# A change to a kernel

A Trainium2 kernel in Tile. Each change is traced through the code before it is run; then its result is given, and at the end why.

## The inputs

From the reference program:

~~~python
D_MODEL = 1024
BATCH = 1
SEQ = 1024
DEPTH = 1
DEC_BATCH = 1
DEC_SEQ = 1024
PAST_LEN = 128
D_CONV = D_MODEL
CONV_WIDTH = 3
GLA_HEADS = 4
GLA_DK = D_MODEL // 2
GLA_DV = D_MODEL
HEAD_K = GLA_DK // GLA_HEADS
HEAD_V = GLA_DV // GLA_HEADS
GATE_RANK = 16
GATE_TEMP = 16.0
CHUNK = 64
EPS = 1e-6
SPLIT_SIZES = (D_CONV, D_CONV, D_CONV, D_CONV,
               GLA_DK, GLA_DK, GLA_DV, GLA_DV,
               GATE_RANK, GATE_RANK,
               D_MODEL, D_MODEL)
N_IN = sum(SPLIT_SIZES)
kernel_name = 'hybrid_conv_gla_bidir_encoder'
_drawn_inputs = setup_inputs
def setup_inputs(seed: int = 0) -> dict:
    key = jax.random.key(seed)
    ks = jax.random.split(key, 24)
    f32 = jnp.float32
    nrm = lambda k, shape, s: jax.random.normal(k, shape, f32) * s
    return {
        'x_prompt': nrm(ks[0], (BATCH, SEQ, D_MODEL), 1.0),
        'x_sample': nrm(ks[1], (DEC_BATCH, DEC_SEQ, D_MODEL), 1.0),
        'c_prompt': nrm(ks[2], (BATCH, D_MODEL), 1.0),
        'c_sample': nrm(ks[3], (DEC_BATCH, D_MODEL), 1.0),
        'w_ada': nrm(ks[4], (DEPTH, D_MODEL, 3 * D_MODEL), 0.5 * D_MODEL ** -0.5),
        'b_ada': nrm(ks[5], (DEPTH, 3 * D_MODEL), 0.02),
        'norm_g': 1.0 + nrm(ks[6], (DEPTH, D_MODEL), 0.02),
        'w_in': nrm(ks[7], (DEPTH, D_MODEL, N_IN), D_MODEL ** -0.5),
        'conv_w': nrm(ks[8], (DEPTH, CONV_WIDTH, D_CONV), CONV_WIDTH ** -0.5),
        'conv_b': nrm(ks[9], (DEPTH, D_CONV), 0.02),
        'w_gate_f': nrm(ks[10], (DEPTH, GATE_RANK, GLA_DK), GATE_RANK ** -0.5),
        'b_gate_f': 1.0 + nrm(ks[11], (DEPTH, GLA_DK), 0.5),
        'w_gate_b': nrm(ks[12], (DEPTH, GATE_RANK, GLA_DK), GATE_RANK ** -0.5),
        'b_gate_b': 1.0 + nrm(ks[13], (DEPTH, GLA_DK), 0.5),
        'gla_norm_g': 1.0 + nrm(ks[14], (DEPTH, GLA_DV), 0.02),
        'w_a_out': nrm(ks[15], (DEPTH, D_CONV, D_MODEL), D_CONV ** -0.5),
        'w_b_out': nrm(ks[16], (DEPTH, GLA_DV, D_MODEL), GLA_DV ** -0.5),
        'w_out': nrm(ks[17], (DEPTH, D_MODEL, D_MODEL), D_MODEL ** -0.5),
        'final_norm_g': 1.0 + nrm(ks[18], (D_MODEL,), 0.02),
    }
def setup_inputs(seed=0):
    import zlib
    import numpy as np
    out = dict(_drawn_inputs(seed))
    spreads = {}
    factors = {'b_ada': 3.341,
     'norm_g': 7.175,
     'conv_b': 64.0,
     'w_gate_b': 28.408,
     'gla_norm_g': 64.0,
     'final_norm_g': 8.321,
     'w_gate_f': 8.0,
     'b_gate_f': 8.0,
     'b_gate_b': 8.0,
     'w_b_out': 2.79}
    for name, (base, spread) in spreads.items():
        noise = np.random.default_rng([zlib.crc32(name.encode()), seed]).standard_normal(out[name].shape)
        drawn = base * np.exp(spread * noise) if base else spread * noise
        out[name] = __import__('jax').numpy.asarray(drawn.astype(out[name].dtype))
    for name, factor in factors.items():
        out[name] = (out[name] * factor).astype(out[name].dtype)
    return out
~~~

## The kernel

This version passes the check below.

~~~python
from contextlib import ExitStack
from itertools import chain
import numpy as np
import concourse.bass as bass
import concourse.tile as tile
from concourse import mybir
from concourse.masks import make_identity
from concourse._compat import with_exitstack
F32 = mybir.dt.float32
F32R = mybir.dt.float32r
U8 = mybir.dt.uint8
AF = mybir.ActivationFunctionType
ALU = mybir.AluOpType
P = 128
D = 1024
KT = D // P
L = 1024
TB = L // P
HALF = 512
NH = 4
DV = 256
RANK = 16
EPS = 1e-6
LEVELS = (1, 2, 4, 8, 16, 32, 64)
MASKED = (1, 2, 4, 8, 16)
DEEP = 41.0
W_AB, W_AC, W_AX, W_AZ, W_Q, W_K, W_V, W_BZ, W_MA, W_MB, W_A, W_B, W_ADA, W_GATE = (
    0, 8, 16, 24, 32, 36, 40, 48, 56, 64, 72, 80, 88, 104)
NTILES = 112
NBIG, NSMALL, NW, NRAW = 10, 8, 2, 3
V_C, V_NG, V_CB, V_GG, V_CW, V_BF, V_BB, V_ADA = 0, 16, 24, 32, 40, 64, 68, 72
NVEC = 96
def sub_ap(t, off, dims):
    a = t[:, :] if len(t.shape) == 2 else t[:, :, :]
    return bass.AP(a.tensor, a.offset + off, [list(a.ap[0])] + [list(x) for x in dims])
@with_exitstack
def encoder_kernel(ctx, tc, x_p, x_s, x_t, weights, w_lr, w_gate, w_out, vectors, b_gate, final_norm_g, masks, y_p, y_s):
    nc = tc.nc
    xs = [x_p[0], x_s[0]]
    ys = [y_p[0], y_s[0]]
    w_out = w_out[0]
    const = ctx.enter_context(tc.tile_pool(name="const", bufs=1))
    sb = ctx.enter_context(tc.tile_pool(name="sb", bufs=1))
    psd = ctx.enter_context(tc.tile_pool(name="psd", bufs=4, space=bass.MemoryType.PSUM))
    psl = ctx.enter_context(tc.tile_pool(name="psl", bufs=2, space=bass.MemoryType.PSUM))
    psm = ctx.enter_context(tc.tile_pool(name="psm", bufs=2, space=bass.MemoryType.PSUM))
    dram = ctx.enter_context(tc.tile_pool(name="dram", bufs=1, space=bass.MemoryType.DRAM))
    def big(name, dtype=F32, shape=(P, 2, L)):
        return sb.tile(list(shape), dtype, name=name, tag="big", bufs=NBIG)
    def small(name, dtype=F32, shape=(P, L)):
        return sb.tile(list(shape), dtype, name=name, tag="small", bufs=NSMALL)
    def dense_ps():
        return psd.tile([P, HALF], F32, name="ps")
    def level_ps():
        return psl.tile([P, HALF], F32, name="pl")
    def misc_ps():
        return psm.tile([P, HALF], F32, name="pm")
    ident = const.tile([P, P], F32, name="ident")
    make_identity(nc, ident)
    vecs = const.tile([P, NVEC], F32, name="vecs")
    mod = const.tile([P, KT, 2, 2], F32, name="mod")
    s1 = const.tile([P, KT, 2], F32, name="s1")
    nbg = const.tile([P, 8], F32, name="nbg")
    consts = const.tile([P, 8], F32, name="consts")
    mhalf, eps = consts[:, :4], consts[:, 4:5]
    nc.vector.memset(mhalf, -0.5)
    nc.vector.memset(eps, EPS)
    ones = const.tile([P, P], F32R, name="ones")
    nc.vector.tensor_scalar(out=ones, in0=ident, scalar1=0.0, scalar2=1.0, op0=ALU.mult, op1=ALU.add)
    scs = const.tile([P, KT, 4], F32R, name="scs")
    sv = const.tile([5, 2, P], F32, name="sv")
    mk = const.tile([P, len(MASKED), P], U8, name="mk")
    hh = sb.tile([P, KT, L], F32R, name="hh")
    hl = sb.tile([P, KT, L], F32R, name="hl")
    ta_d = [dram.tile([KT, P, L], F32, name=f"ta_d{s}") for s in range(2)]
    ob_d = [dram.tile([KT, P, L], F32, name=f"ob_d{s}") for s in range(2)]
    mg_d = [dram.tile([P, KT, L], F32, name=f"mg_d{s}") for s in range(2)]
    r1_d = dram.tile([P, L], F32, name="r1_d")
    gb_d = dram.tile([2, P, D], F32, name="gb_d")
    def staged(src, shape=(P, L), queue=lambda load: None):
        raw = sb.tile(list(shape), F32, name="raw", tag="raw", bufs=NRAW)
        queue(nc.sync.dma_start(out=raw, in_=src))
        return raw
    def split(hi, lo, raw, engine):
        high = nc.scalar.copy(out=hi, in_=raw)
        engine.tensor_sub(out=lo, in0=raw, in1=hi.bitcast(F32))
        return high
    def load_w(i, shape=(KT, P), w=None, **kw):
        with tc.high_priority(offset=30):
            if w is None:
                w = sb.tile([P, 2, *shape], F32R, name="w", tag="w", bufs=NW)
            raw = staged(weights[i].rearrange("p (k c) -> p k c", c=shape[1]), (P, *shape), **kw)
            split(w[:, 0], w[:, 1], raw, nc.vector)
        return w[:, 0], w[:, 1]
    def product(out, terms, first=True, last=True):
        n = len(terms)
        for i, ((ahi, alo), (bhi, blo)) in enumerate(terms):
            nc.tensor.matmul(out, ahi, bhi, start=(first and i == 0), stop=False)
            nc.tensor.matmul(out, ahi, blo, start=False, stop=False)
            nc.tensor.matmul(out, alo, bhi, start=False, stop=(last and i == n - 1))
    def mm3(out, lhs, rhs, ks=range(KT), first=True, last=True):
        product(out, [(lhs(k), rhs(k)) for k in ks], first, last)
    def h_act(k, sl):
        return hh[:, k, sl], hl[:, k, sl]
    def halves(i, use, act=h_act, w=None):
        hi, lo = w or load_w(i)
        for t in range(2):
            sl = slice(t * HALF, (t + 1) * HALF)
            ps = dense_ps()
            for ks in (range(KT // 2), range(KT // 2, KT)):
                mm3(ps, lambda k: (hi[:, k, :], lo[:, k, :]), lambda k: act(k, sl), ks=ks,
                    first=(ks[0] == 0), last=(ks[0] > 0))
                if ks[0]:
                    use(ps, sl)
                yield
    def run(steps):
        for _ in steps:
            pass
    def rms_scale(ss, n, width, name):
        r = sb.tile([P, n], F32, name=name, bufs=2)
        nc.gpsimd.tensor_scalar(out=r, in0=ss, scalar1=1.0 / width, scalar2=EPS,
                                op0=ALU.mult, op1=ALU.add)
        nc.gpsimd.tensor_tensor(out=r, in0=r, in1=mhalf[:, :n], op=ALU.pow)
        return r
    def over_features(parts, out, first=True, last=True):
        for i, x in enumerate(parts):
            for t in range(2):
                nc.tensor.matmul(out(t), ones if x.dtype == F32R else ones.bitcast(F32), x[:, t * HALF:(t + 1) * HALF],
                                 start=(first and i == 0), stop=(last and i == len(parts) - 1))
    def token_scale(sums, out, tmp):
        for t in range(2):
            y, m = out[:, t * HALF:(t + 1) * HALF], tmp[:, t * HALF:(t + 1) * HALF]
            nc.scalar.activation(out=y, in_=sums[t], func=AF.Abs_reciprocal_sqrt, scale=1.0 / D, bias=eps)
            nc.scalar.activation(out=m, in_=y, func=AF.Square, scale=1.0 / 32.0)
            nc.vector.scalar_tensor_tensor(out=m, in0=sums[t], scalar=D * EPS, in1=m, op0=ALU.add, op1=ALU.mult)
            nc.vector.scalar_tensor_tensor(out=y, in0=m, scalar=3.0, in1=y, op0=ALU.subtract, op1=ALU.mult)
    def scale(s, f, x, r):
        nc.vector.scalar_tensor_tensor(out=x, in0=x, scalar=s1[:, f, s:s + 1], in1=r, op0=ALU.mult, op1=ALU.mult)
    def shift(s, f, x, sl):
        by = mod[:, f, 0, s:s + 1]
        nc.scalar.activation(out=hh[:, f, sl], in_=x, func=AF.Identity, bias=by)
        nc.vector.scalar_tensor_tensor(out=hl[:, f, sl], in0=x, scalar=by, in1=hh.bitcast(F32)[:, f, sl],
                                       op0=ALU.add, op1=ALU.subtract)
    order = []
    def after(later, sooner):
        tc.add_manual_dep(later.ins, sooner.ins.name, mybir.DependencyInfo(
            mybir.DependencyClass.NoSync, mybir.DependencyReason.DATA), reason="order")
    def queue(load):
        if order:
            after(load, order[-1])
        order.append(load)
    def ada(i, engines, queue=lambda load: None, silu=None):
        ps = misc_ps()
        for kg in range(2):
            raw = small("araw", shape=(P, 4, 2 * P))
            queue(nc.sync.dma_start(out=raw, in_=weights[i + kg].rearrange("p (k c) -> p k c", c=2 * P)))
            w = big("wa", F32R, (P, 2, 4, 2 * P))
            high = split(w[:, 0], w[:, 1], raw, engines[kg])
            if i + kg == W_ADA:
                after(high, silu)
            for k in range(4):
                for part in range(2):
                    nc.tensor.matmul(ps[:4, :2 * P], scs[:, 4 * kg + k, :], w[:, part, k, :],
                                     start=(kg + k + part == 0), stop=(kg * k * part == 3))
        return ps[:4, :2 * P], raw[:4, 0, :]
    def start():
        rows = small("rows", shape=(NVEC, P))
        queue(nc.sync.dma_start(out=rows, in_=vectors))
        vps = misc_ps()
        nc.tensor.transpose(out=vps[:, :NVEC], in_=rows, identity=ident[:NVEC, :NVEC])
        nc.vector.tensor_copy(out=vecs, in_=vps[:, :NVEC])
        nc.vector.tensor_scalar_mul(out=vecs[:, V_NG:V_NG + KT], in0=vecs[:, V_NG:V_NG + KT], scalar1=-0.5)
        nc.vector.tensor_scalar_mul(out=nbg, in0=vecs[:, V_BF:V_BF + 8], scalar1=-1.0 / 16.0)
        sc = sb.tile([P, 2, KT], F32, name="sc")
        silu = nc.scalar.activation(out=sc.rearrange("p s k -> p (s k)"), in_=vps[:, V_C:V_C + 16], func=AF.Sigmoid)
        nc.gpsimd.tensor_mul(out=sc.rearrange("p s k -> p (s k)"), in0=sc.rearrange("p s k -> p (s k)"),
                             in1=vecs[:, V_C:V_C + 16])
        sct = sc.rearrange("p s k -> p k s")
        nc.gpsimd.tensor_copy(out=scs[:, :, 0:2], in_=sct)
        nc.gpsimd.tensor_sub(out=scs[:, :, 2:4], in0=sct, in1=scs.bitcast(F32)[:, :, 0:2])
        sel = sb.tile([4, 2], F32, name="sel")
        nc.scalar.activation(out=consts[:, 5:6], in_=sc[:, 0, :1], func=AF.Abs_reciprocal_sqrt, bias=eps)
        nc.vector.tensor_add(out=sel, in0=ident[:4, 0:2], in1=ident[:4, 2:4])
        xT = [big("xT") for _ in range(KT // 2)]
        sums = [level_ps(), level_ps()]
        adds = []
        def tokens(i):
            sq = big("sq")
            for b in range(2):
                queue(nc.sync.dma_start(out=xT[i][:, b, :], in_=x_t[0, 2 * i + b]))
                nc.scalar.activation(out=sq[:, b, :], in_=xT[i][:, b, :], func=AF.Square)
            last = i == KT // 2 - 1
            if not last:
                adds.append(nc.vector.tensor_add(out=sq[:, 0, :], in0=sq[:, 0, :], in1=sq[:, 1, :]))
            over_features([sq[:, b, :] for b in range(1 + last)], lambda t: sums[t], i == 0, last)
        def feature(f):
            ps, mrow = ada(W_ADA + 2 * f, (nc.gpsimd if f == 1 else nc.vector, nc.gpsimd), queue, silu)
            yield
            if f == 0:
                after(nc.vector.tensor_copy(out=mrow, in_=ps), adds[-1])
            else:
                nc.scalar.copy(out=mrow, in_=ps)
            tp = misc_ps()
            for j in range(2):
                nc.tensor.matmul(tp[:, 2 * j:2 * j + 2], mrow[:, j * P:(j + 1) * P], sel, start=True, stop=True)
            nc.vector.tensor_tensor(out=mod[:, f], in0=tp[:, :4].rearrange("p (j s) -> p j s", s=2),
                                    in1=sub_ap(vecs, V_ADA + f, [[KT, 2], [0, 2]]), op=ALU.add)
            nc.vector.tensor_scalar(out=s1[:, f, :], in0=mod[:, f, 1, :], scalar1=1.0,
                                    scalar2=vecs[:, V_NG + f:V_NG + f + 1], op0=ALU.add, op1=ALU.mult)
            yield
        first = []
        def products(f, t):
            sl = slice(t * HALF, (t + 1) * HALF)
            for (hi, lo), ps in zip(first, banks):
                mm3(ps[t], lambda k: (hi[:, k, :], lo[:, k, :]), lambda k: h_act(k, sl), ks=[f],
                    first=(f == 0), last=(f == KT - 1))
        def weights_of(i):
            first.append(load_w((W_AC, W_AX, W_AZ)[i], w=big("wf", F32R, (P, 2, KT, P)) if i == 2 else None, queue=queue))
        features = chain(*[feature(f) for f in range(KT)])
        next(features)
        tokens(0)
        tokens(1)
        next(features)
        tokens(2)
        tokens(3)
        weights_of(0)
        rr = small("rr")
        token_scale(sums, rr, small("tmp"))
        weights_of(1)
        next(features)
        weights_of(2)
        banks = [[dense_ps(), dense_ps()], [dense_ps(), dense_ps()], [level_ps(), level_ps()]]
        def halves_of(f):
            for t in range(2):
                sl = slice(t * HALF, (t + 1) * HALF)
                x = xT[f // 2][:, f % 2, sl]
                scale(0, f, x, rr[:, sl])
                shift(0, f, x, sl)
                yield
        run(halves_of(0))
        next(features)
        for f in range(KT):
            ahead = halves_of(f + 1) if f + 1 < KT else iter(())
            for t in range(2):
                products(f, t)
                next(ahead, None)
                next(features, None)
        mf = small("mf", shape=(P, len(MASKED), P))
        nc.sync.dma_start(out=mf, in_=masks)
        nc.vector.tensor_copy(out=mk, in_=mf)
        return [[(b[t], slice(t * HALF, (t + 1) * HALF)) for t in range(2)] for b in banks]
    def gate_rows():
        grow = small("grow", shape=(5, D))
        for s in range(2):
            nc.vector.tensor_copy(out=sv[:, s, :], in_=ident[:5, s:s + 1].broadcast_to([5, P]))
            for i in (s + 2, 4):
                nc.vector.tensor_tensor(out=sv[:, s, :], in0=sv[:, s, :], in1=ident[:5, i:i + 1].broadcast_to([5, P]),
                                        op=ALU.add)
        for i in range(4):
            nc.vector.tensor_copy(out=grow[:4, i * 2 * P:(i + 1) * 2 * P], in_=ada(W_GATE + 2 * i, (nc.vector, nc.vector))[0])
            yield
        nc.sync.dma_start(out=grow[4:5, :], in_=b_gate)
        for s in range(2):
            gb = small("gb")
            for t in range(2):
                sl = slice(t * HALF, (t + 1) * HALF)
                gp = misc_ps()
                nc.tensor.matmul(gp, sv[:, s, :], grow[:, sl], start=True, stop=True)
                nc.vector.tensor_copy(out=gb[:, sl], in_=gp)
            nc.scalar.dma_start(out=gb_d[s], in_=gb)
            yield
    def prepare():
        acc = small("acc")
        for i in range(KT // 2):
            x = big("prep")
            nc.sync.dma_start(out=x, in_=x_t[1, 2 * i:2 * i + 2].rearrange("b p t -> p b t"))
            yield
            nc.scalar.activation(out=x, in_=x, func=AF.Square)
            if i == 0:
                nc.vector.tensor_add(out=acc, in0=x[:, 0, :], in1=x[:, 1, :])
            else:
                for b in range(2):
                    nc.vector.tensor_add(out=acc, in0=acc, in1=x[:, b, :])
            yield
        parts = big("sqp", F32R)
        split(parts[:, 0, :], parts[:, 1, :], acc, nc.vector)
        yield
        sums = [misc_ps(), misc_ps()]
        over_features((parts[:, 0, :], parts[:, 1, :]), lambda t: sums[t])
        token_scale(sums, acc, small("tmp"))
        nc.scalar.dma_start(out=r1_d, in_=acc)
        yield
    def refill(src, scaled):
        if scaled:
            rr = small("rr")
            nc.sync.dma_start(out=rr, in_=r1_d)
        for half in range(2):
            tiles = []
            for i in range(4 * half, 4 * half + 4, 2):
                raw = big("fill")
                nc.sync.dma_start(out=raw, in_=src[i:i + 2].rearrange("b p t -> p b t"))
                tiles += [(i + b, raw[:, b, :]) for b in range(2)]
            if scaled:
                for k, x in tiles:
                    scale(1, k, x, rr)
            if not half:
                yield
            for k, x in tiles:
                if scaled:
                    shift(1, k, x, slice(0, L))
                else:
                    split(hh[:, k, :], hl[:, k, :], x, nc.vector)
            yield
    def mixers(s, started):
        dense = chain(*[conv_tile(s, ct, started if ct == 0 else None) for ct in range(KT)])
        if started:
            for _ in range(10):
                next(dense)
        wgs = small("wgs", F32R, (96, 2, NH * P))
        lrs = small("lrs", F32R, (96, L))
        wraw = small("wraw", F32, (96, 2, NH * P))
        nc.sync.dma_start(out=wraw, in_=w_gate)
        whi = small("whi", F32R, (96, 2, NH * P))
        nc.vector.tensor_copy(out=whi, in_=wraw)
        nc.vector.tensor_copy(out=wgs[:64], in_=wraw[:64])
        nc.vector.tensor_sub(out=wgs[64:96], in0=wraw[64:96], in1=whi.bitcast(F32)[64:96])
        low_ranks(lrs)
        state = {}
        side = chain(prepare(), gate_rows()) if s == 0 else iter(())
        for h in range(NH):
            vals = values(state, h)
            next(vals)
            ahead = decays(state, h, wgs, lrs)
            for i, _ in enumerate(chain(queries(state, h), vals, gates_z(state, h))):
                if i % 3 == 0:
                    next(ahead, None)
                elif i % 6 == 1 and h:
                    next(side, None)
            run(ahead)
            for steps in attention(s, state, h):
                for _ in range(steps):
                    next(dense, None)
        run(dense)
        run(side)
    def low_ranks(lrs):
        raw = staged(w_lr, (P, KT, 2 * RANK))
        w = sb.tile([P, KT, 4 * RANK], F32R, name="wlr", tag="w", bufs=NW)
        split(w[:, :, :2 * RANK], w[:, :, 2 * RANK:], raw, nc.vector)
        lr = small("lr", shape=(2 * RANK, L))
        for t in range(2):
            sl = slice(t * HALF, (t + 1) * HALF)
            ps = dense_ps()
            for k in range(KT):
                for i, h in enumerate(h_act(k, sl)):
                    nc.tensor.matmul(ps[:4 * RANK], w[:, k, :], h, start=(k + i == 0), stop=(k * i == KT - 1))
            nc.scalar.copy(out=lr[:, sl], in_=ps[2 * RANK:4 * RANK])
            nc.vector.tensor_add(out=lr[:, sl], in0=ps[:2 * RANK], in1=lr[:, sl])
            nc.scalar.copy(out=lrs[:32, sl], in_=lr[:, sl])
            nc.vector.tensor_sub(out=lrs[32:64, sl], in0=lr[:, sl], in1=lrs.bitcast(F32)[:32, sl])
            nc.scalar.copy(out=lrs[64:96, sl], in_=lr[:, sl])
    def conv_tile(s, ct, started):
        pr, u, sg = small("pr"), small("u"), small("sg")
        w = [vecs[:, V_CW + 8 * i + ct:V_CW + 8 * i + ct + 1] for i in range(3)]
        def use_c(ps, sl):
            nc.scalar.copy(out=pr[:, sl], in_=ps)
        def use_x(ps, sl):
            nc.vector.tensor_mul(out=pr[:, sl], in0=ps, in1=pr[:, sl])
        def use_z(ps, sl):
            nc.scalar.activation(out=sg[:, sl], in_=ps, func=AF.Sigmoid)
            nc.vector.tensor_mul(out=sg[:, sl], in0=ps, in1=sg[:, sl])
            nc.gpsimd.tensor_mul(out=u[:, sl], in0=u[:, sl], in1=sg[:, sl])
        def use_b(ps, sl):
            nc.vector.tensor_mul(out=u[:, sl], in0=ps, in1=u[:, sl])
        def steps(n, wt, use):
            if started:
                for ps, sl in started[n]:
                    use(ps, sl)
                return iter(range(2))
            return halves(wt + ct, use)
        yield from steps(0, W_AC, use_c)
        yield from steps(1, W_AX, use_x)
        nc.vector.tensor_scalar(out=u, in0=pr, scalar1=w[1], scalar2=vecs[:, V_CB + ct:V_CB + ct + 1],
                                op0=ALU.mult, op1=ALU.add)
        for i, src, dst in ((0, slice(0, L - 1), slice(1, L)), (2, slice(1, L), slice(0, L - 1))):
            nc.vector.scalar_tensor_tensor(out=u[:, dst], in0=pr[:, src], scalar=w[i], in1=u[:, dst],
                                           op0=ALU.mult, op1=ALU.add)
        yield from steps(2, W_AZ, use_z)
        yield from halves(W_AB + ct, use_b)
        nc.scalar.dma_start(out=ta_d[s][ct], in_=u)
    def decays(state, h, wgs, lrs):
        t1, t2, t3 = big("t1"), big("t2"), big("t3")
        state["T", h] = t1
        for slot, d in ((1, 0), (0, 1)):
            i = 4 * d + h
            for t in range(2):
                sl = slice(t * HALF, (t + 1) * HALF)
                z = misc_ps()
                nc.tensor.matmul(z, wgs[:, d, h * P:(h + 1) * P], lrs[:, sl], start=True, stop=True)
                nc.scalar.activation(out=t1[:, slot, sl], in_=z, func=AF.Abs, bias=vecs[:, V_BF + i:V_BF + i + 1])
                nc.scalar.activation(out=t2[:, slot, sl], in_=z, func=AF.Relu, scale=-1.0 / 16.0, bias=nbg[:, i:i + 1])
            yield
        nc.scalar.activation(out=t1, in_=t1, func=AF.Exp, scale=-1.0)
        nc.scalar.activation(out=t1, in_=t1, func=AF.Ln, bias=1.0)
        nc.vector.scalar_tensor_tensor(out=t2, in0=t1, scalar=1.0 / 16.0, in1=t2, op0=ALU.mult, op1=ALU.add)
        yield
        nc.scalar.activation(out=t1, in_=t2, func=AF.Exp, scale=-1.0)
        nc.vector.tensor_scalar_max(out=t3, in0=t1, scalar1=float(np.exp(-DEEP)))
        nc.scalar.activation(out=t3, in_=t3, func=AF.Ln)
        yield
        nc.vector.scalar_tensor_tensor(out=t3, in0=t2, scalar=DEEP, in1=t3, op0=ALU.min, op1=ALU.add)
        nc.vector.scalar_tensor_tensor(out=t1, in0=t3, scalar=1.0, in1=t1,
                                       op0=ALU.subtract, op1=ALU.mult, reverse0=True)
        yield
    def queries(state, h):
        qk = state["qk", h] = big("qk")
        yield from halves(W_Q + h, lambda ps, sl: nc.scalar.mul(out=qk[:, 0, sl], in_=ps, mul=float(P) ** -0.5))
        yield from halves(W_K + h, lambda ps, sl: nc.scalar.copy(out=qk[:, 1, sl], in_=ps))
    def values(state, h):
        V = state["V", h] = big("Vh", F32R, (P, TB, DV)), big("Vl", F32R, (P, TB, DV))
        w = [load_w(W_V + 2 * h + kg, (4, DV), big("wv", F32R, (P, 2, 4, DV))) for kg in range(2)]
        yield
        for g in range(TB // 2):
            ps = psd.tile([P, 2, DV], F32, name="ps")
            for b in range(2):
                ts = slice((2 * g + b) * P, (2 * g + b + 1) * P)
                mm3(ps[:, b, :], lambda k: h_act(k, ts), lambda k: (w[k // 4][0][:, k % 4, :], w[k // 4][1][:, k % 4, :]))
                if b:
                    gs = slice(2 * g, 2 * g + 2)
                    split(V[0][:, gs, :], V[1][:, gs, :], ps, nc.vector)
                yield
    def gates_z(state, h):
        sz = state["sz", h] = big("sz")
        def use(j):
            def silu(ps, sl):
                nc.scalar.activation(out=sz[:, j, sl], in_=ps, func=AF.Sigmoid)
                nc.vector.tensor_mul(out=sz[:, j, sl], in0=ps, in1=sz[:, j, sl])
            return silu
        for j in range(2):
            yield from halves(W_BZ + 2 * h + j, use(j))
    def attention(s, state, h):
        T, qk = state["T", h], state["qk", h]
        qs, kr = qk[:, 0, :], qk[:, 1, :]
        Q, K = big("Q"), big("K")
        AT = small("AT", shape=(P, TB, P))
        nc.vector.tensor_mul(out=Q, in0=T, in1=qs.unsqueeze(1).broadcast_to([P, 2, L]))
        def level_products(km, qm):
            for g in range(2):
                pl = level_ps()
                for j in range(4):
                    c = 4 * g + j
                    nc.tensor.matmul(pl[:, j * P:(j + 1) * P], km[:, c * P:(c + 1) * P], qm(c), start=True, stop=True)
                yield slice(4 * g, 4 * g + 4), pl.rearrange("p (c t) -> p c t", t=P)
        nc.vector.tensor_mul(out=K[:, 0, :], in0=qs, in1=kr)
        for b in range(2):
            nc.vector.tensor_mul(out=sub_ap(K, L + b, [[2, HALF]]), in0=sub_ap(Q, b * (L + 1), [[2, HALF]]),
                                 in1=sub_ap(qk, L + 1 - b, [[2, HALF]]))
        X = big("Xh", F32R), big("Xl", F32R)
        split(*X, K, nc.vector)
        nc.scalar.copy(out=K[:, 0, :], in_=kr)
        nc.vector.tensor_copy(out=K[:, 1, :], in_=kr)
        yield 2
        def own_products(j):
            pls = [level_ps(), level_ps()]
            over_features([x[:, j, :] for x in X], lambda t: pls[t])
            for g in range(2):
                yield slice(4 * g, 4 * g + 4), pls[g].rearrange("p (c t) -> p c t", t=P)
        for cs, pl in own_products(0):
            nc.scalar.copy(out=AT[:, cs, :], in_=pl)
        for i, B in enumerate(LEVELS):
            n = L // (2 * B)
            if B == 1:
                products = own_products(1)
            else:
                km = small("km")
                nc.scalar.copy(out=sub_ap(km, 0, [[2 * B, n], [B, 2], [1, B]]),
                               in_=sub_ap(K, 0, [[2 * B, n], [L + B, 2], [1, B]]))
                products = level_products(km, lambda c: sub_ap(Q, c * P, [[2 * B, P // (2 * B)], [L + B, 2], [1, B]]))
            for cs, pl in products:
                if B in MASKED:
                    nc.vector.copy_predicated(out=AT[:, cs, :], mask=mk[:, i:i + 1, :].broadcast_to([P, 4, P]), data=pl)
                else:
                    for a in range(0, P, 2 * B):
                        lo_, hi_ = slice(a, a + B), slice(a + B, a + 2 * B)
                        nc.scalar.copy(out=AT[lo_, cs, hi_], in_=pl[lo_, :, hi_])
                        nc.scalar.copy(out=AT[hi_, cs, lo_], in_=pl[hi_, :, lo_])
            qv = sub_ap(Q, 0, [[L + B, 2], [2 * B, n], [1, B]])
            nc.vector.tensor_tensor(out=qv, in0=qv, in1=sub_ap(T, B, [[L - B, 2], [2 * B, n], [0, B]]), op=ALU.mult)
            for off_k, off_t in ((0, L + B), (L + B, 0)):
                kv = sub_ap(K, off_k, [[2 * B, n], [1, B]])
                nc.vector.tensor_tensor(out=kv, in0=kv, in1=sub_ap(T, off_t, [[2 * B, n], [0, B]]), op=ALU.mult)
            tv = sub_ap(T, 0, [[L, 2], [2 * B, n]])
            nc.vector.tensor_tensor(out=tv, in0=tv, in1=sub_ap(T, B, [[L, 2], [2 * B, n]]), op=ALU.mult)
            yield 2
        V, sz = state["V", h], state["sz", h]
        Td = sb.tile([P, 2, TB], F32, name="Td", bufs=2)
        nc.vector.tensor_copy(out=Td, in_=sub_ap(T, 0, [[L, 2], [P, TB]]))
        Qs = big("Qh", F32R), big("Ql", F32R)
        split(Qs[0], Qs[1], Q, nc.gpsimd)
        As = big("As", F32R, (P, 2, TB, P))
        split(As[:, 0], As[:, 1], AT, nc.vector)
        chunks = {0: (0, 1, 2, 3, 4, 5, 6), 1: (7, 6, 5, 4, 3, 2, 1)}
        kts = {}
        for d in (1, 0):
            kts[d] = big("kt", F32R, (P, 2, TB, P))
            for j0 in (0, 4):
                part = chunks[d][j0:j0 + 4]
                m = len(part)
                tp = misc_ps()
                for j, c in enumerate(part):
                    nc.tensor.transpose(out=tp[:, j * P:(j + 1) * P], in_=K[:, d, c * P:(c + 1) * P], identity=ident)
                split(kts[d][:, 0, j0:j0 + m, :], kts[d][:, 1, j0:j0 + m, :],
                      tp[:, :m * P].rearrange("p (j t) -> p j t", t=P), nc.vector)
            yield 1
        st = small("st", shape=(P, 4, DV))
        def states(d, out):
            prev = None
            for j0 in range(0, TB - 1, 2):
                ps = misc_ps()
                pair = chunks[d][j0:j0 + 2]
                for j, c in enumerate(pair):
                    product(ps[:, j * DV:(j + 1) * DV],
                            [((kts[d][:, 0, j0 + j, :], kts[d][:, 1, j0 + j, :]), (V[0][:, c, :], V[1][:, c, :]))])
                for j, c in enumerate(pair):
                    new = st[:, 2 * d + (j0 + j) % 2, :]
                    kv = ps[:, j * DV:(j + 1) * DV]
                    if prev is None:
                        nc.vector.tensor_copy(out=new, in_=kv)
                    else:
                        nc.vector.scalar_tensor_tensor(out=new, in0=prev, scalar=Td[:, 1 - d, c:c + 1], in1=kv,
                                                       op0=ALU.mult, op1=ALU.add)
                    prev = new
                    hi, lo = out(c + 1 - 2 * d)
                    split(hi, lo, new, nc.vector)
                yield
        SB = big("SBh", F32R, (P, TB, DV)), big("SBl", F32R, (P, TB, DV))
        for _ in states(1, lambda c: (SB[0][:, c, :], SB[1][:, c, :])):
            yield 1
        SF = big("SF", F32R, (P, 4, 2, DV))
        forward = states(0, lambda c: (SF[:, c % 4, 0, :], SF[:, c % 4, 1, :]))
        for c in range(TB):
            if c % 2 == 0:
                next(forward, None)
                yield 1
            if c % 4 == 0:
                ot = small("ot", shape=(P, 4, DV))
                ss = sb.tile([P, 4], F32, name="oss", bufs=2)
            b = c % 4
            cs = slice(c * P, (c + 1) * P)
            o = misc_ps()[:, :DV]
            terms = [((As[:, 0, c, :], As[:, 1, c, :]), (V[0][:, c, :], V[1][:, c, :]))]
            if c < TB - 1:
                terms.append(((Qs[0][:, 0, cs], Qs[1][:, 0, cs]), (SB[0][:, c, :], SB[1][:, c, :])))
            if c > 0:
                terms.append(((Qs[0][:, 1, cs], Qs[1][:, 1, cs]), (SF[:, c % 4, 0, :], SF[:, c % 4, 1, :])))
            product(o, terms)
            nc.scalar.activation(out=ot[:, b, :], in_=o, func=AF.Square, accum_out=ss[:, b:b + 1])
            nc.scalar.copy(out=ot[:, b, :], in_=o)
            if b != 3:
                continue
            yield 1
            r = rms_scale(ss, 4, DV, "ors")
            nc.vector.tensor_tensor(out=ot, in0=ot, in1=r.unsqueeze(2).broadcast_to([P, 4, DV]), op=ALU.mult)
            yield 1
            half = c // 4
            sl = slice(half * HALF, (half + 1) * HALF)
            for j in range(2):
                i = 2 * h + j
                tp = misc_ps()
                for b in range(4):
                    nc.tensor.transpose(out=tp[:, b * P:(b + 1) * P], in_=ot[:, b, j * P:(j + 1) * P], identity=ident)
                nc.vector.scalar_tensor_tensor(out=sz[:, j, sl], in0=tp, scalar=vecs[:, V_GG + i:V_GG + i + 1],
                                               in1=sz[:, j, sl], op0=ALU.mult, op1=ALU.mult)
                if half:
                    nc.scalar.dma_start(out=ob_d[s][i], in_=sz[:, j, :])
    def merge(s, src, scaled):
        def reload(src):
            tiles = []
            for k in range(KT):
                b = big("b", F32R)
                split(b[:, 0, :], b[:, 1, :], staged(src[k]), nc.vector)
                tiles.append(b)
            return lambda k, sl: (tiles[k][:, 0, sl], tiles[k][:, 1, sl])
        def gate(i):
            sg = small("sg")
            run(halves(W_MA + i, lambda ps, sl: nc.scalar.activation(out=sg[:, sl], in_=ps, func=AF.Sigmoid)))
            return sg
        gates = [gate(0), gate(1)]
        w = load_w(W_A)
        act = reload(ta_d[s])
        m1 = []
        for f in range(KT):
            if f < 4:
                if f % 2 == 0:
                    pair = big("m1")
                m1.append(pair[:, f % 2, :])
            else:
                m1.append(small("m1"))
            run(halves(W_A + f, lambda ps, sl: nc.vector.tensor_mul(out=m1[f][:, sl], in0=ps, in1=gates[f][:, sl]),
                       act, w if f == 0 else None))
            gates.append(gate(f + 2))
        w = load_w(W_B)
        act = reload(ob_d[s])
        for f in range(KT):
            g = gates[KT + f]
            def use(ps, sl):
                nc.vector.tensor_mul(out=g[:, sl], in0=ps, in1=g[:, sl])
                nc.gpsimd.tensor_add(out=g[:, sl], in0=m1[f][:, sl], in1=g[:, sl])
            run(halves(W_B + f, use, act, w))
            w = None
            nc.scalar.dma_start(out=mg_d[s][:, f, :], in_=g)
            if f + 2 < KT:
                gates.append(gate(KT + f + 2))
            if f == KT - 5:
                fill = refill(src, scaled)
            if f in (KT - 5, KT - 3, KT - 2):
                w = load_w(W_B + f + 1)
                next(fill)
    def final():
        fg = small("fg")
        nc.sync.dma_start(out=fg, in_=final_norm_g.unsqueeze(0).broadcast_to([P, D]))
        gb = [small("gb") for _ in range(2)]
        for s in range(2):
            nc.sync.dma_start(out=gb[s], in_=gb_d[s])
        for s in range(2):
            for tb in range(TB):
                ts = slice(tb * P, (tb + 1) * P)
                mg = big("mg", F32R, (P, 2, KT, P))
                split(mg[:, 0], mg[:, 1], staged(mg_d[s][:, :, ts], (P, KT, P)), nc.gpsimd)
                xy = big("xy")
                xt, y = xy[:, 0, :], xy[:, 1, :]
                nc.sync.dma_start(out=xt, in_=xs[s][ts, :])
                edges = (0, HALF, 3 * D // 4, D) if (s, tb) == (1, TB - 1) else (0, HALF, D)
                ss = sb.tile([P, 4], F32, name="ss", bufs=2)
                for i, (lo, hi) in enumerate(zip(edges, edges[1:])):
                    sl = slice(lo, hi)
                    ps = dense_ps()[:, :hi - lo]
                    mm3(ps, lambda k: (mg[:, 0, k, :], mg[:, 1, k, :]), lambda k: h_act(k, sl))
                    nc.vector.tensor_mul(out=y[:, sl], in0=ps, in1=gb[s][:, sl])
                    nc.vector.tensor_add(out=y[:, sl], in0=y[:, sl], in1=xt[:, sl])
                    nc.scalar.activation(out=xt[:, sl], in_=y[:, sl], func=AF.Square, scale=float(D) ** -0.5,
                                         accum_out=ss[:, i:i + 1])
                    if i:
                        nc.gpsimd.tensor_scalar(out=ss[:, i:i + 1], in0=ss[:, i:i + 1], scalar1=ss[:, i - 1:i],
                                                scalar2=EPS if hi == D else 0.0, op0=ALU.add, op1=ALU.add)
                r = sb.tile([P, 1], F32, name="rs", bufs=2)
                nc.gpsimd.tensor_tensor(out=r, in0=ss[:, i:i + 1], in1=mhalf[:, :1], op=ALU.pow)
                for t, queue in enumerate((nc.sync, nc.scalar)):
                    sl = slice(t * HALF, (t + 1) * HALF)
                    nc.vector.scalar_tensor_tensor(out=y[:, sl], in0=y[:, sl], scalar=r, in1=fg[:, sl],
                                                   op0=ALU.mult, op1=ALU.mult)
                    queue.dma_start(out=ys[s][ts, sl], in_=y[:, sl])
    started = start()
    mixers(0, started)
    merge(0, x_t[1], True)
    mixers(1, None)
    merge(1, w_out.rearrange("(k p) c -> k p c", p=P), False)
    final()
_OUTS = [((1, L, D), "float32"), ((1, L, D), "float32")]
def _masks():
    i = np.arange(P)
    out = np.zeros((P, len(MASKED), P), np.float32)
    for n, b in enumerate(MASKED):
        blk = i // b
        out[:, n, :] = (blk[:, None] // 2 == blk[None, :] // 2) & (blk[:, None] != blk[None, :])
    return out
def _layout(x_prompt, x_sample, c_prompt, c_sample, w_ada, b_ada, norm_g, w_in, conv_w, conv_b, w_gate_f, b_gate_f,
            w_gate_b, b_gate_b, gla_norm_g, w_a_out, w_b_out, w_out, final_norm_g):
    w_in, w_ada = w_in[0], w_ada[0]
    def tiles(w, k=KT):
        nk, nc = D // (k * P), w.shape[1] * k // D
        return w.reshape(nk, k, P, nc, D // k).transpose(3, 0, 2, 1, 4).reshape(nk * nc, P, D)
    cols = np.split(w_in, np.cumsum([D, D, D, D, D // 2, D // 2, D, D, 2 * RANK, D])[:], axis=1)
    a_b, a_c, a_x, a_z, q, k, v, b_z, lr, m_a, m_b = cols
    shift, scale, gate = np.split(w_ada, 3, axis=1)
    mods = np.stack([shift.reshape(D, KT, P), scale.reshape(D, KT, P)], axis=2).reshape(D, 2 * D)
    weights = np.concatenate([tiles(a_b), tiles(a_c), tiles(a_x), tiles(a_z), tiles(q), tiles(k), tiles(v, 4),
                              tiles(b_z), tiles(m_a), tiles(m_b), tiles(w_a_out[0]), tiles(w_b_out[0]),
                              tiles(mods, 4), tiles(gate, 4)])
    assert weights.shape == (NTILES, P, D)
    w_gate = np.zeros((96, 2, NH * P), w_in.dtype)
    for g in range(3):
        w_gate[32 * g:32 * g + RANK, 0] = w_gate_f[0]
        w_gate[32 * g + RANK:32 * g + 2 * RANK, 1] = w_gate_b[0]
    vectors = np.concatenate([a.reshape(-1, P) for a in (
        c_prompt, c_sample, norm_g, conv_b, gla_norm_g, conv_w, b_gate_f, b_gate_b, b_ada)])
    x_t = np.stack([x_prompt[0].T, x_sample[0].T]).reshape(2, KT, P, L)
    return {"x_p": x_prompt, "x_s": x_sample, "x_t": x_t, "weights": weights,
            "w_lr": lr.reshape(KT, P, 2 * RANK).transpose(1, 0, 2), "w_gate": w_gate, "w_out": w_out,
            "vectors": vectors, "b_gate": b_ada[:, 2 * D:], "final_norm_g": final_norm_g, "masks": _masks()}
def kernel(**inputs):
    import concourse.bacc as _bacc
    from concourse.bass_utils import run_bass_kernel_spmd as _run
    nc = _bacc.Bacc("TRN2", target_bir_lowering=False, num_devices=1)
    arrays, args = {}, []
    for name, a in _layout(**inputs).items():
        a = np.ascontiguousarray(a)
        arrays[f"in_{name}_dram"] = a
        args.append(nc.dram_tensor(f"in_{name}_dram", a.shape, mybir.dt.from_np(a.dtype), kind="ExternalInput").ap())
    for i, (shape, dtype) in enumerate(_OUTS):
        dt = mybir.dt.from_np(np.dtype(dtype))
        args.append(nc.dram_tensor(f"out_{i}_dram", shape, dt, kind="ExternalOutput").ap())
    with tile.TileContext(nc) as tc:
        encoder_kernel(tc, *args)
    r = _run(nc, [arrays], core_ids=[0])
    return tuple(r.results[0][f"out_{i}_dram"] for i in range(len(_OUTS)))
~~~

## The check

Each version is built for the chip and then run in the instruction-level simulator with its race detector on. The run must end, and the outputs must be finite and agree with the reference within bounds. A version can fail by a data race, a semaphore race, a deadlock, NaN or inf, wrong values, a read of memory that it has not written, or a refusal by the build. The simulator fills memory that was never written with NaN and refuses most reads of bytes that still belong to an earlier tile. Tile gives a tile its slot at its first write; tiles of one tag take their slots in the order in which the code first writes them, while other ready work may be reordered; a deadlock over slots is found when the kernel is built.

## Change 1, to the kernel above

~~~diff
--- before.py
+++ after.py
@@ -68,7 +68,7 @@
     ones = const.tile([P, P], F32R, name="ones")
     nc.vector.tensor_scalar(out=ones, in0=ident, scalar1=0.0, scalar2=1.0, op0=ALU.mult, op1=ALU.add)
     scs = const.tile([P, KT, 4], F32R, name="scs")
-    sv = const.tile([5, 2, P], F32, name="sv")
+    sc = const.tile([P, 2, KT], F32, name="sc")
     mk = const.tile([P, len(MASKED), P], U8, name="mk")
     hh = sb.tile([P, KT, L], F32R, name="hh")
     hl = sb.tile([P, KT, L], F32R, name="hl")
@@ -171,7 +171,6 @@
         nc.vector.tensor_copy(out=vecs, in_=vps[:, :NVEC])
         nc.vector.tensor_scalar_mul(out=vecs[:, V_NG:V_NG + KT], in0=vecs[:, V_NG:V_NG + KT], scalar1=-0.5)
         nc.vector.tensor_scalar_mul(out=nbg, in0=vecs[:, V_BF:V_BF + 8], scalar1=-1.0 / 16.0)
-        sc = sb.tile([P, 2, KT], F32, name="sc")
         silu = nc.scalar.activation(out=sc.rearrange("p s k -> p (s k)"), in_=vps[:, V_C:V_C + 16], func=AF.Sigmoid)
         nc.gpsimd.tensor_mul(out=sc.rearrange("p s k -> p (s k)"), in0=sc.rearrange("p s k -> p (s k)"),
                              in1=vecs[:, V_C:V_C + 16])
@@ -250,24 +249,28 @@
         nc.vector.tensor_copy(out=mk, in_=mf)
         return [[(b[t], slice(t * HALF, (t + 1) * HALF)) for t in range(2)] for b in banks]
     def gate_rows():
-        grow = small("grow", shape=(5, D))
-        for s in range(2):
-            nc.vector.tensor_copy(out=sv[:, s, :], in_=ident[:5, s:s + 1].broadcast_to([5, P]))
-            for i in (s + 2, 4):
-                nc.vector.tensor_tensor(out=sv[:, s, :], in0=sv[:, s, :], in1=ident[:5, i:i + 1].broadcast_to([5, P]),
-                                        op=ALU.add)
-        for i in range(4):
-            nc.vector.tensor_copy(out=grow[:4, i * 2 * P:(i + 1) * 2 * P], in_=ada(W_GATE + 2 * i, (nc.vector, nc.vector))[0])
+        acc = big("gacc")
+        for k in range(KT):
+            raw = staged(weights[W_GATE + k])
+            for seq, engine in enumerate((nc.vector, nc.vector)):
+                out, by = acc[:, seq, :], sc[:, seq, k:k + 1]
+                if k == 0:
+                    engine.tensor_scalar_mul(out=out, in0=raw, scalar1=by)
+                else:
+                    engine.scalar_tensor_tensor(out=out, in0=raw, scalar=by, in1=out, op0=ALU.mult, op1=ALU.add)
             yield
-        nc.sync.dma_start(out=grow[4:5, :], in_=b_gate)
-        for s in range(2):
-            gb = small("gb")
+        bias = small("bias")
+        nc.sync.dma_start(out=bias, in_=b_gate.broadcast_to([P, D]))
+        parts = big("gh", F32R), big("gl", F32R)
+        split(*parts, acc, nc.vector)
+        yield
+        for seq in range(2):
+            sums = [misc_ps(), misc_ps()]
+            over_features([x[:, seq, :] for x in parts], lambda t: sums[t])
             for t in range(2):
                 sl = slice(t * HALF, (t + 1) * HALF)
-                gp = misc_ps()
-                nc.tensor.matmul(gp, sv[:, s, :], grow[:, sl], start=True, stop=True)
-                nc.vector.tensor_copy(out=gb[:, sl], in_=gp)
-            nc.scalar.dma_start(out=gb_d[s], in_=gb)
+                nc.vector.tensor_add(out=acc[:, seq, sl], in0=sums[t], in1=bias[:, sl])
+            nc.scalar.dma_start(out=gb_d[seq], in_=acc[:, seq, :])
             yield
     def prepare():
         acc = small("acc")
@@ -326,22 +329,22 @@
         nc.vector.tensor_sub(out=wgs[64:96], in0=wraw[64:96], in1=whi.bitcast(F32)[64:96])
         low_ranks(lrs)
         state = {}
-        side = chain(prepare(), gate_rows()) if s == 0 else iter(())
+        sides = {1: prepare(), 2: gate_rows()} if s == 0 else {}
         for h in range(NH):
             vals = values(state, h)
             next(vals)
-            ahead = decays(state, h, wgs, lrs)
+            ahead, side = decays(state, h, wgs, lrs), sides.get(h, iter(()))
             for i, _ in enumerate(chain(queries(state, h), vals, gates_z(state, h))):
                 if i % 3 == 0:
                     next(ahead, None)
-                elif i % 6 == 1 and h:
+                if i % 2 == 1:
                     next(side, None)
             run(ahead)
+            run(side)
             for steps in attention(s, state, h):
                 for _ in range(steps):
                     next(dense, None)
         run(dense)
-        run(side)
     def low_ranks(lrs):
         raw = staged(w_lr, (P, KT, 2 * RANK))
         w = sb.tile([P, KT, 4 * RANK], F32R, name="wlr", tag="w", bufs=NW)
@@ -629,7 +632,8 @@
                 xy = big("xy")
                 xt, y = xy[:, 0, :], xy[:, 1, :]
                 nc.sync.dma_start(out=xt, in_=xs[s][ts, :])
-                edges = (0, HALF, 3 * D // 4, D) if (s, tb) == (1, TB - 1) else (0, HALF, D)
+                last = (s, tb) == (1, TB - 1)
+                edges = (0, HALF, 3 * D // 4, D) if last else (0, HALF, D)
                 ss = sb.tile([P, 4], F32, name="ss", bufs=2)
                 for i, (lo, hi) in enumerate(zip(edges, edges[1:])):
                     sl = slice(lo, hi)
@@ -644,8 +648,8 @@
                                                 scalar2=EPS if hi == D else 0.0, op0=ALU.add, op1=ALU.add)
                 r = sb.tile([P, 1], F32, name="rs", bufs=2)
                 nc.gpsimd.tensor_tensor(out=r, in0=ss[:, i:i + 1], in1=mhalf[:, :1], op=ALU.pow)
-                for t, queue in enumerate((nc.sync, nc.scalar)):
-                    sl = slice(t * HALF, (t + 1) * HALF)
+                for lo, hi, queue in zip(edges, edges[1:], (nc.sync, nc.scalar, nc.sync)) if last else ((0, D, nc.sync),):
+                    sl = slice(lo, hi)
                     nc.vector.scalar_tensor_tensor(out=y[:, sl], in0=y[:, sl], scalar=r, in1=fg[:, sl],
                                                    op0=ALU.mult, op1=ALU.mult)
                     queue.dma_start(out=ys[s][ts, sl], in_=y[:, sl])
@@ -675,7 +679,7 @@
     mods = np.stack([shift.reshape(D, KT, P), scale.reshape(D, KT, P)], axis=2).reshape(D, 2 * D)
     weights = np.concatenate([tiles(a_b), tiles(a_c), tiles(a_x), tiles(a_z), tiles(q), tiles(k), tiles(v, 4),
                               tiles(b_z), tiles(m_a), tiles(m_b), tiles(w_a_out[0]), tiles(w_b_out[0]),
-                              tiles(mods, 4), tiles(gate, 4)])
+                              tiles(mods, 4), gate.reshape(KT, P, D)])
     assert weights.shape == (NTILES, P, D)
     w_gate = np.zeros((96, 2, NH * P), w_in.dtype)
     for g in range(3):
~~~

### Trace

1. The hunks, in order.
 - `sv` (const) is dropped and `sc` [P, 2, KT] F32 becomes a const tile.
 - `start()` loses its own `sc = sb.tile(...)`.
 - `gate_rows()` is rewritten. It now uses one `big` `gacc`, eight `raw` tiles, a `small` `bias`, two `big` F32R tiles and two pairs of `misc_ps` banks, and writes `gb_d`.
 - `mixers` replaces one chained side generator with `sides = {1: prepare(), 2: gate_rows()}`, stepped on odd i and drained before attention.
 - `final()` gets `last`, and its output loop runs either over one full row or over three pieces.
 - `_layout` replaces `tiles(gate, 4)` with `gate.reshape(KT, P, D)`.

2. `sc`: is every byte written before the new read? `silu = nc.scalar.activation(out=sc.rearrange(...), in_=vps[:, V_C:V_C + 16], func=AF.Sigmoid)` writes all 16 columns. `nc.gpsimd.tensor_mul` then multiplies them by `vecs[:, V_C:V_C + 16]`. Both are emitted in `start()`, which runs before `mixers(0, started)`. No assignment to `sc` remains inside `start`, so the name resolves to the outer tile. The const pool gives it a slot of its own that is not reused. Const memory shrinks by the 1024 bytes of `sv` and gains 64 bytes before padding, while `sb` loses one tile, so space does not grow materially.

3. Layout. `vectors` begins with c_prompt as 8 rows of 128, then c_sample as 8 rows. After the transpose, column s*8+k at partition p holds c_s[128k+p], so `sc[:, seq, k:k+1]` is silu(c) for input features 128k..128k+127. The new host layout makes `weights[W_GATE + k][p, col]` equal to gate[128k+p, col], so the rows match. Tile count: 104 through W_ADA's 16 (88..103), plus 8, gives 112, and the assert holds. Does another reader still want the old gate layout? `ada` is now called only with `W_ADA + 2 * f`, f=0..7, tiles 88..103. None does.

4. `gate_rows` arithmetic by hand.
 - k=0: `engine.tensor_scalar_mul(out=out, in0=raw, scalar1=by)` writes acc[:,0,:] and then acc[:,1,:] in full.
 - k=1..7: `scalar_tensor_tensor` adds raw*by in place, with the output exactly on in1. The two SBUF tensor inputs both start at partition 0, and the [P,1] scalar is fp32, which VectorE takes as a pointer scalar.
 - After k=7, acc[p, seq, col] is the partial dot product of partition p.
 - `split(*parts, acc, nc.vector)` makes high and low halves of shape [P,2,1024], using the same form as `split(*X, K, nc.vector)`.
 - `over_features` multiplies by `ones`, which sums the 128 partitions into every output row. Bias is then added, so each row is gate plus b. That is the [P, D] broadcast form that `gb_d[s]` carried before through `sv`.
 
 The two-part split keeps the precision that `prepare` has for its own sums.

5. PSUM groups. `sums = [misc_ps(), misc_ps()]` takes both psm slots, one bank each. The order is i=0: t=0 and t=1 with start; i=1: t=0 and t=1 with stop. Each group has its own bank, so the zero region that the Trainium skill's PSUM page gives to a starting matmul (the whole 2 KiB bank) cannot clear the sibling's bits. A 512-column fp32 output is exactly 2048 bytes. Reads are `nc.vector.tensor_add(out=acc[:, seq, sl], in0=sums[t], in1=bias[:, sl])`, with one PSUM input, which is legal. No yield stands between first write and last read, so no other psm tile falls between them in program order. Could seq=1 wait for ever? Its first write waits only for the adds of seq=0, which need nothing later. Closed.

6. Does overwriting `acc` harm the split? The seq=0 adds write acc[:,0,:] after `split` has read all of acc, and later work reads only `parts` and acc's own rows. That is a write after read on a tracked tile. The store `nc.scalar.dma_start(out=gb_d[seq], in_=acc[:, seq, :])` covers [128,1024], and `final()` reads `gb_d[s]` much later through the same DRAM tile.

7. `bias`: `b_gate` has shape (1, 1024), and `broadcast_to([P, D])` gives the (1,D)-to-(P,D) form that `final_norm_g.unsqueeze(0).broadcast_to([P, D])` also produces. A repeated source is allowed for a DMA, as the Trainium skill's DMA page says. All 1024 columns are written before use.

8. Side stepping. The loop has 8+8+8 = 24 steps, i=0..23, so 12 odd ones. `prepare` yields 4*2+1+1 = 10 times and `gate_rows` 8+1+2 = 11 times. Both end inside the loop (`gate_rows` at i=23), and `run(side)` drains any remainder. `prepare` at h=1 comes before `refill` reads `r1_d` in `merge(0, ...)`. For s=1 `sides` is empty and `iter(())` serves.

9. Do ten `big` slots suffice at h=2?
 - i=0: `wv` twice, t1, t2: four.
 - i=1: qk and gacc: six.
 - i=9: t3, Vh, Vl: nine. This is the peak before t2 and t3 end at i=12.
 - i=15: values end and both `wv` are free; k=7 is done.
 - i=17: t1, qk, Vh, Vl, gacc, sz, gh, gl: eight.
 
 At attention, gacc, gh and gl have no later access, so its own count is unchanged. At h=1 the peak is eight with `prep`, at i=9. Since every tag's need fits in program order, the earliest unfinished instruction can always get a slot, and first writes within a tag follow code order.

10. `small`: wgs, lrs, up to pr, u, sg from a suspended conv tile, plus `bias` makes six of eight. With `prepare`'s acc and tmp it makes seven. `raw`: each gate tile is used by two vector operations before the yield, so at most one is held by this generator out of three. Neither closes a cycle.

11. `final()`. `last` is true only for s=1, tb=7. The conditional expression in the `for` covers the whole zip, giving (0,512), (512,768), (768,1024) on sync, scalar, sync. Otherwise it is one piece (0, 1024, nc.sync). Is `i` still the last index for `r`? `r` is computed before the output loop, and that loop no longer rebinds `i`. `y` is scaled once per column either way, and each output row is stored completely. `queue` was already a local name there.

12. Weighing. No fault was found. The riskiest new access is `gacc`, which lives in a `big` slot through most of the h=2 projections. It is closed by the count of nine at i=9 and by `run(side)` before attention. The next risk is the moved read `sc[:, seq, k:k+1]`, closed by the two full writes in `start()`. The forecast is a pass, with residual doubt only over slot pressure.

Verdict before the run: it passes the check (chance of passing: 90 in 100).

### Result

The version passed the check.

## Why change 1 passed

A near version deadlocked:

~~~text
DeadlockException: Deadlock detected!
Tile SBl_4445 (needed by I-4455, InstTensorTensor from kernel.py::86) is waiting for a slot of tag 'big' of pool 'sb' (bufs=10); all of that tag's slots are held by As_4381, Qh_4377, Ql_4378, SBh_4444, Vh_3466, Vl_3467, gacc_3634, kt_4384, kt_4416, sz_3856.
Tile pm_4533 (needed by I-4534, InstMatmult from kernel.py::98) is waiting for a slot of tag 'pm' (without tag= or offset=, a tile's tag is its name) of pool 'psm' (bufs=2); all of that tag's slots are held by pm_4472, pm_4498.
[cut]
~~~

From that version to this one:

~~~diff
--- before.py
+++ after.py
@@ -330,20 +330,20 @@
         low_ranks(lrs)
         state = {}
-        side = chain(prepare(), gate_rows()) if s == 0 else iter(())
+        sides = {1: prepare(), 2: gate_rows()} if s == 0 else {}
         for h in range(NH):
             vals = values(state, h)
             next(vals)
-            ahead = decays(state, h, wgs, lrs)
+            ahead, side = decays(state, h, wgs, lrs), sides.get(h, iter(()))
             for i, _ in enumerate(chain(queries(state, h), vals, gates_z(state, h))):
                 if i % 3 == 0:
                     next(ahead, None)
-                elif i % 3 == 1 and h:
+                if i % 2 == 1:
                     next(side, None)
             run(ahead)
+            run(side)
             for steps in attention(s, state, h):
                 for _ in range(steps):
                     next(dense, None)
         run(dense)
-        run(side)
     def low_ranks(lrs):
         raw = staged(w_lr, (P, KT, 2 * RANK))
~~~

A tight place is attention at h=2, when `SBl` is first written. The near version's message lists ten holders of `big` there: `As`, `Qh`, `Ql`, `SBh`, `Vh`, `Vl`, `gacc`, two `kt` and `sz`. Without `gacc` nine remain, and `SBl` takes the tenth slot, so attention fills NBIG = 10 by itself.

In the near version one chained side generator advanced at `elif i % 3 == 1 and h`, eight times a head. At h=1 that used eight of `prepare()`'s ten yields. At h=2 it used the last two and then six of `gate_rows()`, k=0 to 5. `gacc` was therefore suspended half-summed across attention. Its remaining accesses, and the first writes of `gh` and `gl` in the same tag, come after `SBl` in code order, so its slot could not be freed. The blocked `pm` is in the same message; its two holders are likely stuck behind this wait.

Here `sides = {1: prepare(), 2: gate_rows()}` starts `gate_rows()` at h=2, `if i % 2 == 1` gives twelve steps for its eleven yields, and `run(side)` stands before `attention(s, state, h)`. All accesses to `gacc`, `gh` and `gl` thus precede attention in code order. The deciding rule, first writes of one tag in code order, comes from the check's text; the message shows the full tag.

On a chip. No chip run of this version is shown, and a pass in the simulator leaves that open.

The trace in hindsight. The forecast was right. Steps 8 and 9 decided it: the side work ends before attention, so `gacc`, `gh` and `gl` need no slot there. Step 9 is false in "At h=1 the peak is eight with `prep`, at i=9": two `wv`, `qk`, `t1`, `t2`, `t3`, `Vh`, `Vl` and `prep` make nine, still within ten. Step 9 also left attention's own count unformed; it is exactly ten when `SBl` is written. The other recounted numbers hold: 24 loop steps, 10 and 11 yields, nine at i=9 for h=2, eight at i=17. Step 11's "no longer rebinds `i`" is wrong about the earlier code: the old output loop, `for t, queue in enumerate((nc.sync, nc.scalar))`, did not rebind `i` either; its conclusion stands. The pass settles the doubt over slot pressure left in step 12.

To carry over. When a side generator holding a slot is interleaved with a phase that fills its tag, count its yields against the steps given and check that its last access comes before that phase in code order.
